# A change to a kernel

A Trainium2 kernel in raw Bass. Each change is traced through the code before it is run; then its result is given, and at the end why.

## The inputs

From the reference program:

~~~python
D_MODEL = 2048
BATCH = 1
SEQ = 256
DEPTH = 1
MEM_LEN = 256
MEM_HEADS = 4
MEM_HEAD_DIM = D_MODEL // MEM_HEADS
SC_W = D_MODEL // 4
SC_K = 3
RW_HEAD_DIM = 64
RW_W = D_MODEL // 4
RW_HEADS = RW_W // RW_HEAD_DIM
RW_LORA_W = 96
RW_LORA_A = 96
RW_LORA_G = 256
RW_DECAY_SCALE = math.exp(-0.5)
RW_LN_EPS = 64e-5
RET_HEADS = 4
RET_DK = 128
RET_DV = 2 * RET_DK
RET_CHUNK = 128
RET_LN_EPS = 1e-5
NSA_HEADS = 8
NSA_KV_HEADS = 2
NSA_DH = 64
NSA_GROUP = NSA_HEADS // NSA_KV_HEADS
CMP_LEN = 32
CMP_STRIDE = 16
CMP_HIDDEN = 256
SEL_BLOCK = 64
SEL_TOP = 16
WINDOW = 512
Q_BLOCK = 128
FFN_DIM = 5632
FFN_K = 3
ROPE_THETA = 10000.0
EPS = 1e-6
N_BRANCH = 4
SC_SIZES = (SC_W, SC_W, SC_W)
RW_SIZES = (RW_W, RW_W, RW_W, RW_LORA_W, RW_LORA_A, RW_LORA_G)
RET_SIZES = (RET_HEADS * RET_DK, RET_HEADS * RET_DK, RET_HEADS * RET_DV, RET_HEADS * RET_DV)
NSA_SIZES = (NSA_HEADS * NSA_DH,) + (NSA_KV_HEADS * NSA_DH,) * 6 + (NSA_HEADS * 3,)
GATE_SIZES = (D_MODEL,) * N_BRANCH
~~~

The reference program's inputs, by name, type and shape:

~~~text
x: float32 [1, 256, 2048]
mem: float32 [1, 256, 2048]
positions: int32 [1, 256]
ln_mix_pre: float32 [1, 2048]
ln_mix_post: float32 [1, 2048]
ln_mem_q: float32 [1, 2048]
ln_mem_kv: float32 [1, 2048]
ln_mem_post: float32 [1, 2048]
ln_ffn_pre: float32 [1, 2048]
ln_ffn_post: float32 [1, 2048]
w_in: float32 [1, 2048, 16088]
sc_conv: float32 [1, 3, 512]
rw_mu: float32 [1, 1984]
rw_w0: float32 [1, 512]
rw_w2: float32 [1, 96, 512]
rw_a0: float32 [1, 512]
rw_a2: float32 [1, 96, 512]
rw_g2: float32 [1, 256, 512]
rw_k_k: float32 [1, 512]
rw_k_a: float32 [1, 512]
rw_r_k: float32 [1, 8, 64]
rw_lnx_g: float32 [1, 512]
rw_lnx_b: float32 [1, 512]
nsa_cmp_pos: float32 [1, 2, 32, 64]
nsa_cmp_w1: float32 [1, 2, 2048, 256]
nsa_cmp_w2: float32 [1, 2, 256, 64]
w_branch: float32 [1, 2560, 2048]
w_out: float32 [1, 2048, 2048]
mem_wq: float32 [1, 2048, 2048]
mem_wkv: float32 [1, 2048, 4096]
mem_wo: float32 [1, 2048, 2048]
ffn_w_up: float32 [1, 2048, 11264]
ffn_conv_w: float32 [1, 3, 11264]
ffn_conv_b: float32 [1, 11264]
ffn_w_down: float32 [1, 5632, 2048]
~~~

## The kernel

This version passes the check below. Parts that the changes do not touch are left out, as marked.

~~~python
import math
from contextlib import ExitStack
import numpy as np
import concourse.bass as bass
from concourse import mybir
D = 2048
T = 256
P = 128
KT = D // P
MEM_HEADS, MEM_DH = 4, 512
RW_TILES, RW_CH = 4, 64
NCH = T // RW_CH
# ... lines 13 to 15 left out
NCMP = (T - 32) // 16 + 1
# ... lines 17 to 23 left out
def constant_columns():
    p = np.arange(P)
    i = np.arange(P)[None, :]
    cols = {}
# ... lines 28 to 31 left out
    cols["rot128"] = rot
    rot = np.zeros((P, P))
# ... lines 34 to 36 left out
    cols["rot64"] = rot
    cols["ones64"] = (p[:, None] // 64 == i // 64).astype(float)
    cols["ones128"] = np.ones((P, P))
    for g in range(2):
        cols[f"dup{g}"] = (p[:, None] == 64 * g + i % 64).astype(float)
    s, t = (p % 64)[:, None], np.arange(64)[None, :]
    cols["strict"] = (s < t).astype(float)
    cols["incl"] = (s <= t).astype(float)
    for n in range(6):
        b = 1 << n
# ... lines 47 to 52 stand in the diff
    cols["cmp_neg"] = np.where(seen, 0.0, NEG)
    cols["cmp_seen"] = seen.astype(float)
    cols["inv_ret"] = (1.0 / 10000.0 ** np.linspace(0.0, 1.0, 64))[p % 64][:, None]
    cols["inv_nsa"] = (10000.0 ** (-np.arange(0, 64, 2) / 64.0))[p % 32][:, None]
    return cols
def decay_table():
    d = np.arange(T)[None, :] - np.arange(P)[:, None]
    out = []
    for h in range(RET_HEADS):
        lg = math.log(1.0 - 2.0 ** (-5.0 - h))
        dec = np.where(d >= 0, np.exp(np.maximum(d, 0) * lg), 0.0) * 128 ** -0.5
        out += [dec, dec[:, :P]]
    return np.concatenate(out, 1).astype(np.float32)
def build_constants():
    cols = constant_columns()
    at, out = {}, 0
    for k, v in cols.items():
        at[k] = (out, v.shape[1])
        out += v.shape[1]
    return np.concatenate([v for v in cols.values()], 1).astype(np.float32), at
# ... lines 73 to 76 left out
VEC_AT = {}
for _n, _c in VEC:
    VEC_AT[_n] = (sum(c for _, c in VEC[:len(VEC_AT)]), _c)
NVEC = sum(c for _, c in VEC)
GROUPS, GROUP_CHUNKS = 4, 21
MIX = ([("rw", i) for i in (4, 5, 6, 7, 0, 1, 2, 3, 8, 9, 10, 11)] + [("zw", 0), ("za", 0), ("rw", 12), ("rw", 13)]
       + [("sc", i) for i in range(12)] + [("kv", i) for i in range(6)] + [("cmp", i) for i in range(4)]
       + [("q", i) for i in range(4)]
       + [("rq", i) for i in range(4)] + [("rk", i) for i in range(4)] + [("rv", i) for i in range(8)]
       + [("rg", i) for i in range(8)])
M_GATES = len(MIX)
for _g in range(GROUPS):
    MIX += [("gate", 16 * _g + i) for i in range(16)] + [("br", 5 * _g + i) for i in range(5)]
NMIX = len(MIX)
# ... lines 91 to 97 stand in the diff
          (14, 16, P, ("rw", 13)))
SCALED = [("shift", 0), ("shift", 1), ("shift", 2), ("shift", 3), ("shift", 4), ("sc", 0), ("sc", 1), ("sc", 2), ("sc", 3),
          ("kv", 0), ("kv", 1), ("q", 0), ("rq", 0), ("rk", 0), ("rg", 0), ("rg", 1)]
SCALED = {key: n + 1 for n, key in enumerate(SCALED)}
def split_at(m, h):
    return 2 * m + h + 1 if m >= 2 else 2 * h + m + 1
M_WOUT = NMIX
# ... lines 105 to 119 left out
def program(nc, A, const_dram, decay_dram, const_at, out):
    f32, i32 = mybir.dt.float32, mybir.dt.int32
    ALU, ACT, AX = mybir.AluOpType, mybir.ActivationFunctionType, mybir.AxisListType
    MUL, ADD, SUB, MAX, MIN = ALU.mult, ALU.add, ALU.subtract, ALU.max, ALU.min
    ctx = ExitStack()
    with ctx:
        def sb(name, shape, dt=f32):
            return ctx.enter_context(nc.sbuf_tensor(name, shape, dt))
        sems = {}
        def sem(name):
            if name not in sems:
                sems[name] = ctx.enter_context(nc.semaphore(name))
            return sems[name]
# ... lines 133 to 145 left out
        def partr(a, *dims):
            return part(a, *dims, dt=mybir.dt.float32r)
        raw = part(0, 2, 2, 8, P)
        wsplit = [partr(8192, 2, 8, P), partr(10240, 2, 8, P), partr(4096, 2, 8, P), partr(6144, 2, 8, P)]
        H = partr(12288, KT, 2 * T)
        trig = part(20480, 2, 2, T)
        cross = part(21504, 2, T)
        gsig = part(22016, T)
        arena = part(22272, 27600)
        def cc(name):
            a, n = const_at[name]
            return cst[:, a:a + n]
        def vv(name, i=0, n=1, rows=P):
            a, _ = VEC_AT[name]
            return vec[0:rows, a + i:a + i + n]
        def slab(a, n, t=None):
            ap = arena[:, a:a + n]
            return ap if t is None else ap.rearrange("p (i t) -> p i t", t=t)
        bank = ctx.enter_context(nc.psum_tensor("bank", [P, 2, 512], f32))
        big = bank[:, :, 0:T]
        sm = ctx.enter_context(nc.psum_tensor("sm", [P, 6, 512], f32))
        A0 = 22272
# ... lines 168 to 170 left out
        posf, posi = slab(23056, 256), part(A0 + 23312, T, dt=i32)
        zp = slab(0, 4112, 257)
        Z = slab(4112, 4096, T)
        sA = [slab(1024 * i, 1024) for i in range(4)]
        sB = [slab(8208 + 1024 * i, 1024) for i in range(4)]
        QR = slab(12304, 2048).rearrange("p (g two t) -> p g two t", two=2, t=64)
        sD = [slab(14352 + 1024 * i, 1024) for i in range(2)]
        sE = [slab(16400 + 1024 * i, 1024) for i in range(3)]
        scb = slab(19472, 1536).rearrange("p (b s t) -> p b s t", b=2, t=T)
        sct = slab(21008, 256)
        kvr = slab(21264, 1536, T)
        qn = slab(23056, 1024, T)
        kx = slab(24080, 2048).rearrange("p (b g h t) -> p b g h t", b=2, g=2, h=2)
        lora = slab(24080, 2048, 512)
        obr_sc = slab(26128, 1024, T)
        cw2k, cw2v = slab(27152, 256, P), slab(27408, 128, 64)
        vtok = slab(6160, 512).rearrange("p (b s c) -> p b s c", b=2, s=2)
# ... lines 188 to 194 stand in the diff
        sig, cs, dW = sA[0:3]
        aa = slab(21264, 1024)
        gl, kk, tmp, bonus = sB
        Bd, Cd = sD
        Zr, Zk, Zv, Zl = [slab(4112 + 1024 * i, 1024) for i in range(4)]
# ... lines 200 to 207 left out
        hidK = small[:, 80:140].rearrange("p (k c) -> p k c", k=2)
# ... lines 209 to 220 left out
        rv = slab(12304, 2048).rearrange("p (s c) -> p s c", s=2)
# ... lines 222 to 254 left out
        def y_done(quad, n):
            return (sem("half_used"), 2 * (M_DOWN + 11 * quad + 10) + 2) if n else (sem("y_mm"), quad + 1)
        block = ctx.enter_context(nc.Block())
        @block.sync
        def _(sp):
            def load_x(q):
                sp.dma_start(xT[:, 4 * q:4 * q + 4, :], A["xT"][:, 4 * q:4 * q + 4, :]).then_inc(sem(f"x_loaded{q}"), 16)
            hl, split = [sem(f"half_loaded{i}") for i in range(4)], sem("lo_done")
            def load(m, w, at):
                cols = w.shape[1]
# ... lines 265 to 299 left out
            for j in range(KT):
                load(M_WOUT + j, A["w_out"][j], one)
                if j == 1:
                    sp.wait_ge(sem("half_used"), 2 * (M_WOUT - 3) + 2)
                    sp.dma_start(memn, A["memT"]).then_inc(sem("mem_loaded"), 16)
                if j == 3:
                    sp.wait_ge(sem("half_used"), 2 * (M_WOUT - 3) + 2)
# ... lines 307 to 322 left out
        def _(pe):
            outd, half_used, lo_done = sem("chunk_out"), sem("half_used"), sem("lo_done")
            def columns_of(pair, s):
                return bank[:, s, :] if pair == 0 else sm[:, 2 * pair - 2 + s, :]
            def token_half(n, h, s, x, k0, dst, first, last):
                w = wsplit[(2 * n + h) % 4].rearrange("p l k c -> p l (k c)").rearrange("p l (k c) -> p l k c", c=4 * P)
                pe.wait_ge(lo_done, 2 * n + h + 1)
                for j in range(2):
                    k = k0 + 2 * h + j
                    xh, xl = x[:, k, s * P:(s + 1) * P], x[:, k, T + s * P:T + (s + 1) * P]
                    pe.matmul(dst, xh, w[:, 0, j, :], start=first and h == 0 and j == 0, stop=False,
                              skip_group_check=True)
                    pe.matmul(dst, xh, w[:, 1, j, :], start=False, stop=False, skip_group_check=True)
                    mm = pe.matmul(dst, xl, w[:, 0, j, :], start=False, stop=last and h == 1 and j == 1,
                                   skip_group_check=True)
                return mm
            def retention_values(n, step):
# ... lines 340 to 345 left out
                for h, s in order:
                    if c == 0 and h == 0:
                        pe.wait_ge(outd, first - 1 + 4 * quad + s)
                    mm = token_half(n, h, s, H, 4 * c, bank[:, s, :], c == 0, c == 3)
                    if s == 1:
                        mm.then_inc(half_used, 1)
                    elif c == 3 and h == 1:
                        mm.then_inc(sem("rv_first"), 1)
            def gate_half(n, h):
                g, i = divmod(MIX[n][1], 16)
                unit, c = divmod(i, 4)
                for s in range(2):
                    if c == 0 and h == 0:
                        if g == 0 and unit == 0:
                            pe.wait_ge(outd, M_GATES - 1 + s)
# ... lines 361 to 368 left out
                    mm = token_half(n, h, s, H, 4 * c, columns_of(unit, s), c == 0, c == 3)
                mm.then_inc(half_used, 1)
            def branch_half(n, h):
                g, b = divmod(MIX[n][1], 5)
# ... lines 373 to 379 left out
                mm.then_inc(half_used, 1)
            def merged_turned(g):
                pe.wait_ge(sem("merged"), g + 1)
                for k in range(4):
                    for s in range(2):
                        c = k % 2 * T + s * P
# ... lines 386 to 391 stand in the diff
                    retention_values(n, h)
                    return
                if what == "gate":
                    gate_half(n, h)
                    return
# ... lines 397 to 406 stand in the diff
                for term in ("high", "low") if h == 0 else ("low", "high"):
# ... lines 408 to 422 stand in the diff
                w = wsplit[2 * n + q // 2]
                for k in range(4 * q, 4 * q + 4):
                    pe.matmul(bank[:, n, :], w[:, 0, k % 8, :], H[:, k, :], start=k == 0, stop=False, skip_group_check=True)
            def first_low(n, h):
                pe.wait_ge(lo_done, split_at(n, h))
                for k in range(8 * h, 8 * h + 8):
                    mm = pe.matmul(bank[:, n, T:2 * T], wsplit[2 * n + h][:, 1, k % 8, :], H[:, k, 0:T], start=False,
                                   stop=h == 1 and k == 15, skip_group_check=True)
                return mm
            at_half = [4]
            def go(n, h=0):
                while at_half[0] < 2 * n + h:
                    mix_half(*divmod(at_half[0], 2))
                    at_half[0] += 1
            def sumsq(src, need, first, done, tiles=KT):
                for k in range(tiles):
# ... lines 439 to 564 left out
            def nsa_dup():
                pe.wait_ge(sem("scaled"), SCALED["kv", 0])
# ... lines 567 to 570 left out
                mm.then_inc(sem("nsa_dup_mm"), 1)
            def nsa_rot_k():
                pe.wait_ge(sem("scaled"), SCALED["kv", 1])
# ... lines 574 to 591 left out
            def nsa_cmp_out():
                pe.wait_ge(sem("nsa_hid"), 1)
# ... lines 594 to 604 left out
            def nsa_rot_kc():
                pe.wait_ge(sem("nsa_ready"), 2)
                pe.matmul(sm[:, 4, 64:94], cc("rot64"), kc0, start=True, stop=True).then_inc(sem("nsa_rope_mm"), 1)
# ... lines 608 to 647 left out
            def unit_pv(u):
# ... lines 649 to 656 left out
                for h in range(2):
# ... lines 658 to 660 left out
                    mm = pe.matmul(sm[r, 4 + q % 2, P:T], vtok[:, b, 1, 64 * g:64 * g + 64],
                                   pT[:, 512 + h * P:512 + (h + 1) * P], start=False, stop=False,
                                   skip_group_check=True)
                if b == 1:
                    mm = pe.matmul(sm[:, 4 + q % 2, 0:T], vcx[:, g, :], pcT[:, q, :], start=False, stop=True,
                                   skip_group_check=True)
# ... lines 667 to 695 left out
            for q in range(4):
# ... lines 697 to 699 left out
                if q == 1:
                    first_low(0, 0).then_inc(half_used, 1)
            first_low(0, 1).then_inc(half_used, 1)
            first_low(1, 0).then_inc(half_used, 1)
            first_low(1, 1).then_inc(half_used, 1)
# ... lines 705 to 769 left out
            rw_chunk_b(2)
            go(37, 1)
            rw_chunk_c(2)
            go(38)
# ... lines 774 to 779 stand in the diff
            nsa_cmp_out()
            go(40)
            rw_mean()
            go(40, 1)
# ... lines 784 to 825 left out
            def low_products(m, h, at, x, k0, n, dst, stop):
                pe.wait_ge(lo_done, at(2, 2 * m + h + 1))
# ... lines 828 to 832 left out
            def products(m, at, x0, k0, n0, x1, k1, n1, dst, start=True, stop=True, split=None):
# ... lines 834 to 836 left out
                low_products(m, 0, at, x0, k0, n0, dst, False).then_inc(half_used, 1)
# ... lines 838 to 840 left out
                high_products(m, 1, at, x1, k1, n1, dst, False, stop).then_inc(half_used, 1)
# ... lines 842 to 847 left out
            def quarter(m, q, x):
                w, o, b = wsplit[(2 * m + q // 2) % 4], q % 2 * 4, bank[:, m % 2, :]
                pe.wait_ge(lo_done, 2 * m + q // 2 + 1)
# ... lines 851 to 856 left out
            def two_chunks(m, x, ready, base, between):
                pe.wait_ge(prod_out, m - R_OFF - 1)
                pe.wait_ge(ready, base + 2)
                half(m, 0, x, start=True).then_inc(half_used, 1)
# ... lines 861 to 868 left out
                quarter(m, 3, x).then_inc(half_used, 1)
                quarter(m + 1, 3, x).then_inc(half_used, 2)
# ... lines 871 to 874 left out
            def y_norm(value):
                pe.wait_ge(sem("y_acc"), value)
                pe.matmul(sm[:, 5, 0:T], cc("ones128"), acc, start=True, stop=True).then_inc(sem("norm_mm"), 1)
# ... lines 878 to 890 left out
            def values_half(quad, c, h, s):
# ... lines 892 to 895 left out
                pe.wait_ge(lo_done, 2 * m + h + 1)
# ... lines 897 to 903 left out
                if s != V_FIRST:
                    mm.then_inc(half_used, 1)
# ... lines 906 to 958 left out
            pe.matmul(sm[:, 5, 0:T], cc("ones128"), sq[:, 1, :], start=False, stop=True).then_inc(sem("norm_mm"), 1)
            for q in range(4):
                pe.wait_ge(sem("stream_split"), 12 + q + 1)
                for c in range(2):
# ... lines 963 to 965 left out
                    if q % 2 == 0:
                        pe.wait_ge(lo_done, 2 * m + q // 2 + 1)
                    w = wsplit[(2 * m + q // 2) % 4]
                    for k in range(4 * q, 4 * q + 4):
                        pe.matmul(bank[:, m % 2, :], w[:, 0, k % 8, :], X1[:, k, :], start=k == 0, stop=False,
                                  skip_group_check=True)
# ... lines 972 to 974 left out
                    if q == 1 and c == 0:
                        mm.then_inc(half_used, 1)
                    elif q == 3:
                        mm.then_inc(half_used, 1 + c)
# ... lines 979 to 986 left out
            def down_half(quad, c, h, s):
# ... lines 988 to 999 left out
                pe.wait_ge(lo_done, 2 * m + h + 1)
# ... lines 1001 to 1006 left out
                if s != FIRST:
                    mm.then_inc(half_used, 1)
# ... lines 1009 to 1023 left out
        def _(act):
            outd = sem("chunk_out")
            act.sem_inc(sem("prod_out"), 2)
            act.dma_start(vec[:, :], A["vec"]).then_inc(sem("gains_loaded"), 16)
            cp, idt = ACT.Copy, ACT.Identity
# ... lines 1029 to 1035 left out
            half_loaded, half_used = [sem(f"half_loaded{i}") for i in range(4)], sem("half_used")
            one = lambda k, v: v
            def high(m, h, at, n=8):
                act.wait_ge(half_loaded[2 * (m % 2) + h], at(8, 16 * (m // 2 + 1)))
                if m >= 2:
                    act.wait_ge(half_used, at(2, 2 * m + h - 3))
                act.activation(wsplit[(2 * m + h) % 4][:, 0, 0:n, :], raw[:, m % 2, h, 0:n, :], cp)                    .then_inc(sem("hi_done"), 1)
            def x_high(q):
                act.wait_ge(sem(f"x_loaded{q}"), 16)
                for k in range(4 * q, 4 * q + 4):
                    act.activation(H[:, k, 0:T], xT[:, k, :], cp, scale=vv("ln_mix_pre", k)).then_inc(sem("hsplit_high"), 1)
# ... lines 1047 to 1053 left out
            x_high(3)
            for q in range(4):
                act.activation(sq0[:, 4 * q:4 * q + 4, :], xT[:, 4 * q:4 * q + 4, :], ACT.Square) \
                   .then_inc(sem("x_sq"), 1)
# ... lines 1058 to 1064 stand in the diff
                    g, unit = i // 16, i // 4 % 4
                    if g == 0 and unit == 3:
                        act.wait_ge(sem("obr_split"), 1)
                    elif unit == 0:
                        act.wait_ge(sem("merged"), g)
                    for s in range(2):
                        z = bank[:, s, :] if unit == 0 else sm[:, 2 * unit - 2 + s, :]
# ... lines 1072 to 1082 stand in the diff
                    k, z = divmod(at_half[0], 2)
                    at_half[0] += 1
                    if z == 0:
                        if k:
                            high(k + 1, 1, one)
                    else:
                        high(k + 2, 0, one)
                        mix_cross(k)
            def trig_sin():
                act.wait_ge(sem("trig_arg"), 1)
                act.activation(trig[:, :, :, :], trig[:, :, :, :], ACT.Sin).then_inc(sem("trig_ready"), 1)
            def rw_kk():
                act.wait_ge(sem("rw_mixed"), 1)
                for i in range(4):
                    mm = act.activation(s4(kk)[:, i, :], s4(Zk)[:, i, :], cp, scale=vv("rw_k_k", i))
# ... lines 1098 to 1125 left out
            def rw_gout():
                act.wait_ge(sem("rw_g_mm"), 1)
                act.activation(gl, sm[:, 0:2, :].rearrange("p b t -> p (b t)"), cp).then_inc(sem("rw_g_out"), 1)
            def wide(b, w=64):
                return sm[:, b:b + 2, :].rearrange("p b (g t) -> p (b g) t", t=w)
            def rw_v_out():
                act.wait_ge(sem("rw_s_mm"), 4)
                act.activation(g16(Vt), wide(2), cp).then_inc(sem("rw_v_out"), 1)
            def rw_c_out():
                act.wait_ge(sem("rw_s_mm"), 6)
                act.activation(g16(Ct), wide(2), cp).then_inc(sem("rw_s4_out"), 1)
# ... lines 1137 to 1139 left out
            def rw_rhs_out(c):
                act.wait_ge(sem("rw_rhs_mm"), c + 1)
                act.activation(q2(X0), quad(0, 0), cp).then_inc(sem("rw_rhs_out"), 1)
            def rw_y_out(c):
                act.wait_ge(sem("rw_y_mm"), c + 1)
                for b in range(2):
                    mm = act.activation(g16(Yc).rearrange("p (i c) t -> p i c t", c=4)[:, 2 * b:2 * b + 2, c, :],
                                        sm[:, b, 128:256].rearrange("p (j t) -> p j t", t=64), cp)
# ... lines 1148 to 1154 left out
            def nsa_kx():
                act.wait_ge(sem("zeroed"), 5)
                act.wait_ge(sem("nsa_dupk_mm"), 1)
                for h in range(2):
                    r = slice(64 * h, 64 * h + 64)
                    for b in range(2):
                        mm = act.activation(kx[r, b, :, h, :], sm[r, 4 + b, :].rearrange("p (g t) -> p g t", g=2), cp)
                mm.then_inc(sem("nsa_kx"), 1)
            def nsa_vt():
# ... lines 1164 to 1170 stand in the diff
                    mm = act.activation(vcx[r, :, 64 * h:64 * h + 64],
# ... lines 1172 to 1185 stand in the diff
            def nsa_pcT():
                act.wait_ge(sem("nsa_cmpT_mm"), 1)
                act.activation(pcT, sm[0:64, 4:6, :].rearrange("p b (q t) -> p (b q) t", t=T), cp) \
                   .then_inc(sem("nsa_pcT"), 1)
# ... lines 1190 to 1200 left out
            def unit_pT(u):
# ... lines 1202 to 1205 left out
                act.activation(pT[:, 512:768], sm[:, 3, 0:256], cp).then_inc(sem("nsa_pT"), 1)
                if u % 2 == 0 and u:
                    unit_o(u // 2 - 1)
            def unit_o(q):
                act.wait_ge(sem("nsa_pv_mm"), 2 * q + 2)
                act.activation(obr_nsa[:, q, :], sm[:, 4 + q % 2, 0:T], cp).then_inc(sem("nsa_o"), 1)
            def obr_high(src, n, x, name, need):
                act.wait_ge(sem(name), need)
                act.activation(X2[:, x:x + n, 0:T], src, cp).then_inc(sem("obr_high"), 1)
# ... lines 1215 to 1313 left out
            def cross_out(m, at, b):
                act.wait_ge(half_used, at(2, 2 * m + 2))
                act.activation(cross[:, b, :], bank[:, b, T:2 * T], cp).then_inc(sem("cross_out"), 1)
# ... lines 1317 to 1365 left out
            def turned(h):
                act.wait_ge(sem("ma_T_mm"), h + 1)
                act.activation(pmT[:, h % 2].rearrange("p s t -> p (s t)"), sm[:, 2, :], cp).then_inc(sem("ma_pT"), 1)
# ... lines 1369 to 1372 left out
            def values_out(quad, n):
# ... lines 1374 to 1376 left out
                else:
                    act.wait_ge(half_used, 2 * (M_MV + 4 * quad + 3) + 2)
# ... lines 1379 to 1402 left out
            def y_weighted(k):
                act.activation(yT[:, k, :], yT[:, k, :], cp, scale=vv("ln_mem_post", k)).then_inc(sem("y_weighted"), 1)
# ... lines 1405 to 1413 left out
            for q in range(4):
                act.wait_ge(sem("res_ready"), 4 + q + 1)
                for k in range(4 * q, 4 * q + 4):
                    act.activation(X1[:, k, 0:T], res[:, k, :], cp, scale=vv("ln_ffn_pre", k)).then_inc(sem("res_high"), 1)
                act.activation(msq[:, 4 * q:4 * q + 4, :], res[:, 4 * q:4 * q + 4, :], ACT.Square).then_inc(sem("res_sq"), 1)
            w2, b0 = VEC_AT["ffn_conv_w"][0] + 176, VEC_AT["ffn_conv_b"][0]
            def ffn_group(i, first, g, head):
                def inner_high(p):
                    act.wait_ge(sem("ffn_product"), i * PAIR_STEP + (2 * first + p + 1))
                    gt = slice(p, p + 1) if head else bass.ds(i * PAIR_STEP + p, 1)
                    act.activation(g[:, gt, 0:T], gtmp.unsqueeze(1), cp).then_inc(sem("g_high"), 1)
# ... lines 1425 to 1431 left out
                def gelu(p):
                    act.wait_ge(sem("ffn_tap"), at(2, 2 * (4 * first + 2 * p + 1)))
                    act.activation(ub[:, p % 2, 0, :], ub[:, p % 2, 0, :], ACT.Gelu_apprx_tanh).then_inc(sem("ffn_act"), 1)
# ... lines 1435 to 1474 left out
            def residual_scaled(n):
# ... lines 1476 to 1480 left out
                act.activation(x, x, cp, scale=root5c[:, s:s + 1]).then_inc(sem("res_T"), 1)
# ... lines 1482 to 1500 left out
        def _(pool):
# ... lines 1502 to 1508 left out
            pool.memset(kcx, 0.0).then_inc(sem("zeroed"), 1)
            pool.memset(zp[:, :, 0:1], 0.0).then_inc(sem("zeroed"), 1)
            pool.memset(seg, 1.0).then_inc(sem("zeroed"), 1)
            pool.wait_ge(sem("zeroed"), 3)
            pool.memset(g16(seg)[:, :, 0:1], 0.0).then_inc(sem("zeroed"), 1)
            def difference(m):
                a, b, rows, last = SHIFTS[m]
                pool.wait_ge(sem("scaled"), SCALED["shift", m])
                pool.tensor_tensor(Z[0:rows, a:b, :], zp[0:rows, a:b, 0:256], zp[0:rows, a:b, 1:257], SUB) \
# ... lines 1518 to 1525 left out
            link(pool.tensor_tensor(Bd, kk, aa, MUL))
            pool.wait_ge(sem("rw_exps"), 2)
            pool.tensor_tensor(Bd, Bd, cs, MUL)
            pool.wait_ge(sem("rw_cum"), 4)
# ... lines 1530 to 1535 stand in the diff
                pool.wait_ge(sem("scaled"), SCALED["sc", i])
                link(pool.tensor_tensor(c, c, x, MUL))
                link(pool.tensor_scalar(x, c, w[2], None, MUL))
                link(pool.tensor_scalar(t, c, w[1], None, MUL))
                link(pool.tensor_tensor(x[:, 1:], x[:, 1:], t[:, :T - 1], ADD))
                link(pool.tensor_scalar(t, c, w[0], None, MUL))
                link(pool.tensor_tensor(x[:, 2:], x[:, 2:], t[:, :T - 2], ADD))
                pool.tensor_tensor(obr_sc[:, i, :], x, b, MUL).then_inc(sem("sc_done"), 1)
            for i in range(4):
                short_conv(i)
            pool.wait_ge(sem("sc_done"), 4)
            pool.sem_inc(sem("branches"), 1)
            pool.wait_ge(sem("rw_s_mm"), 4)
            pool.memset(slab(6672, 256), 0.0).then_inc(sem("zeroed"), 1)
            pool.memset(vcx, 0.0).then_inc(sem("zeroed"), 1)
            pool.wait_ge(sem("nsa_hid"), 1)
            pool.tensor_copy(hidV[:, :, :, 1, :].rearrange("p k g c -> p (k g) c"),
                             hidV[:, :, :, 0, :].rearrange("p k g c -> p (k g) c")).then_inc(sem("nsa_hidV"), 1)
# ... lines 1554 to 1608 left out
        def _(dve):
# ... lines 1610 to 1621 left out
            def scaled_quarter(dst, src, q, name, done, n):
                for k in range(4 * q, 4 * q + 4):
                    mm = stt(dst[:, k, :], src[:, k, :], vv(name, k), rstd[:, :], MUL, MUL)
                mark(mm, done, n)
            one = lambda k, v: v
            def low(m, h, at, n=8):
                dve.wait_ge(sem("hi_done"), at(2, split_at(m, h)))
                w = wsplit[(2 * m + h) % 4]
                tt(w[:, 1, 0:n, :], raw[:, m % 2, h, 0:n, :], w[:, 0, 0:n, :].bitcast(f32), SUB).then_inc(sem("lo_done"), 1)
            def token_shift(m):
                a, b, rows, _ = SHIFTS[m]
                dve.wait_ge(sem("rw_diff"), m + 1)
                for i in range(a, b):
                    mm = stt(Z[0:rows, i, :], Z[0:rows, i, :], vv("rw_mu", i, rows=rows), zp[0:rows, i, 1:257], MUL, ADD)
# ... lines 1636 to 1642 stand in the diff
                        dve.wait_ge(sem("rw_y_mm"), NCH)
                    for s in range(2):
                        if s == 0:
                            dve.wait_ge(sem("rv_first"), i // 4 + 1)
                        else:
                            dve.wait_ge(sem("half_used"), 2 * n + 2)
                        ts(rv[:, s, i // 4 * 512:i // 4 * 512 + 512], bank[:, s, :], rcol[:, s:s + 1], None, MUL) \
                            .then_inc(sem("chunk_out"), 1 if s else 3)
                    return
                if what == "br":
                    branch_product(n)
                    return
                dve.wait_ge(sem("mix_cross"), CROSSED[n])
                rows, s, c = P, bank[:, n % 2, 0:T], cross[:, n % 2, :]
                if what == "rw":
                    d = zp[:, i if i < 12 else i + 2, 1:257]
                elif what == "zw":
                    d, rows = zp[:, 12, 1:257], 96
                elif what == "za":
                    d, rows = zp[:, 13, 1:257], 120
                elif what == "sc":
                    if i >= 6 and i % 3 == 0:
                        dve.wait_ge(sem("sc_done"), i // 3 - 1)
# ... lines 1666 to 1680 stand in the diff
                    d = rqk[:, i, :]
                elif what == "rk":
                    d = rqk[:, 4 + i, :]
                else:
# ... lines 1685 to 1687 left out
                tt(d[0:rows], s[0:rows], c[0:rows], ADD).then_inc(sem("chunk_out"), 1)
            def branch_product(n):
                g, b = divmod(MIX[n][1], 5)
                unit = BRANCH_OF[b]
                dve.wait_ge(sem("half_used"), 2 * n + 2)
                dve.wait_ge(sem("gate_out"), 8 * g + 2 * unit + 2)
                z = bank[:, :, :] if unit == 0 else sm[:, 2 * unit - 2:2 * unit, :]
# ... lines 1695 to 1698 left out
            def merged_low(g):
                dve.wait_ge(sem("stream_high"), g + 1)
                tt(X1[:, 4 * g:4 * g + 4, T:2 * T], sm[:, 4:6, :].rearrange("p b (k t) -> p (b k) t", t=T),
                   X1[:, 4 * g:4 * g + 4, 0:T].bitcast(f32), SUB).then_inc(sem("stream_split"), 1)
# ... lines 1703 to 1721 left out
            def scaled(key, last, x, n):
                dve.wait_ge(sem("chunk_out"), AT[last] + 1)
                tt(x, x, bc(rstd[0:x.shape[0], :], n), MUL).then_inc(sem("scaled"), 1)
            def scaled_shift(m):
                a, b, _, last = SHIFTS[m]
                if m == 3:
                    dve.wait_ge(sem("chunk_out"), AT[last] + 1)
# ... lines 1729 to 1809 left out
            dve.wait_ge(sem("zeroed"), 4)
# ... lines 1811 to 1869 left out
            def level2(n):
                dve.wait_ge(sem("rw_p2_mm"), 2 * n - 1)
                mm = tt(g16(Xm), g16(Xm), wide(2), SUB)
                if n < 5:
                    dve.wait_ge(sem("rw_p2_mm"), 2 * n)
                    mm = tt(g16(Zm), g16(Zm), wide(0), SUB)
                mark(mm, "rw_x_ready", n + 1)
            def nsa_blocks(kv):
                dve.wait_ge(sem("nsa_dup_mm"), 1)
                src = sm[:, 4 + kv, :].rearrange("p (g c l o) -> p g c l o", g=2, l=8, o=2)
                for o in range(2):
                    r = slice(64 * o, 64 * o + 64)
                    for hi in range(2):
                        for g in range(2):
                            pos = vv("cmp_pos", 16 * kv + 8 * hi, 8)[r]
                            mm = tt(blk[r, kv, 8 * hi:8 * hi + 8, g, :],
                                    src[r, g, hi:hi + NCMP, :, o].rearrange("p c l -> p l c"),
                                    bl(pos, NCMP), ADD)
# ... lines 1888 to 1895 stand in the diff
            q2 = lambda a: a.rearrange("p (b t) -> p b t", b=2)
            wc = WC.rearrange("p (i c) -> p i c", c=4)
            def state(c):
                dve.wait_ge(sem("rw_ds_mm"), c + 1)
# ... lines 1900 to 2123 left out
            def ma_low(h):
                s = slice(4 * h, 4 * h + 4)
                dve.wait_ge(sem("ma_o_high"), h + 1)
                tt(X2[:, s, T:2 * T], sm[:, 3:5, :].rearrange("p b (k t) -> p (b k) t", t=T),
                   X2[:, s, 0:T].bitcast(f32), SUB).then_inc(sem("ma_o"), 1)
            def add_cross(dst, number, b):
                dve.wait_ge(sem("cross_out"), number)
                tt(dst, bank[:, b:b + 1, 0:T], cross[:, b:b + 1, :], ADD).then_inc(sem("prod_out"), 1)
            def crossed(m):
                return m - R_OFF - 1 - (KT if m >= M_WQ else 0)
            def low_quarter(dst, src, q, need, first, done):
                s = slice(4 * q, 4 * q + 4)
                dve.wait_ge(sem(need), first + q)
                tt(dst[:, s, T:2 * T], src[:, s, :], dst[:, s, 0:T].bitcast(f32), SUB).then_inc(sem(done), 1)
# ... lines 2138 to 2286 left out
            def residual_turned(n):
                b, t = divmod(n, 4)
                dst = resT[32 * t:32 * t + 32].rearrange("p s (k b c) -> p b s k c", b=4, c=32)[:, b]
                src = res[32 * b:32 * b + 32].rearrange("p k (s t c) -> p t s k c", s=2, c=32)[:, t]
                dve.transpose(dst, src).then_inc(sem("res_turned"), 1)
# ... lines 2292 to 2329 left out
def tiles(w, m=P):
    k = w.shape[0] // P
    return w.reshape(k, P, w.shape[1] // m, m).transpose(2, 1, 0, 3).reshape(w.shape[1] // m, P, k * m)
# ... lines 2333 to 2337 left out
def layout(x):
# ... lines 2339 to 2342 left out
    a["xT"] = x["x"][0].T.reshape(KT, P, T).transpose(1, 0, 2)
    a["memT"] = x["mem"][0].T.reshape(KT, P, T).transpose(1, 0, 2)
    a["positions"] = x["positions"]
    a["w_rw"] = np.concatenate([tiles(w_in[:, RW:RW + 1536]), tiles(w_in[:, RW + 1728:RW + 1984])])
    za = np.concatenate([w_in[:, RW + 1632:RW + 1728], w_in[:, NSA + 1280:NSA + 1304], np.zeros((D, 8), np.float32)], 1)
    a["w_zwa"] = np.concatenate([tiles(w_in[:, RW + 1536:RW + 1664]), tiles(za)])
    sc = tiles(w_in[:, :1536])
    a["w_sc"] = sc.reshape(3, 4, P, -1).transpose(1, 0, 2, 3).reshape(12, P, -1)
    a["w_nq"] = tiles(w_in[:, NSA:NSA + 512])
    a["w_kv"] = tiles(w_in[:, NSA + 512:NSA + 1280])
    a["w_rq"] = tiles(w_in[:, RET:RET + 512])
    a["w_rk"] = tiles(w_in[:, RET + 512:RET + 1024])
    a["w_rv"] = wide(w_in[:, RET + 1024:RET + 2048])
    a["w_rg"] = tiles(w_in[:, RET + 2048:RET + 3072])
# ... lines 2357 to 2363 stand in the diff
    a["lora_g"] = x["rw_g2"][0].reshape(2, P, 512).transpose(1, 0, 2)
    a["w_out"], a["w_q"], a["w_o"] = [tiles(x[k][0]) for k in ("w_out", "mem_wq", "mem_wo")]
    a["w_mk"] = tiles(x["mem_wkv"][0][:, :D])
    a["w_mv"] = wide(x["mem_wkv"][0][:, D:])
    up = tiles(x["ffn_w_up"][0])
    a["w_up"] = up.reshape(2, FT, P, -1).transpose(1, 0, 2, 3).reshape(2 * FT, P, -1)
# ... lines 2370 to 2375 left out
    parts["rw_mu"] = columns(np.concatenate([mu[:1632], z(32), mu[1632:1728], z(32), mu[1728:]]))
    parts["cmp_pos"] = x["nsa_cmp_pos"][0].reshape(2, 16, P).transpose(2, 0, 1).reshape(P, 32)
    pair = lambda v: v.reshape(-1, 2, FT, P).transpose(3, 0, 2, 1).reshape(P, -1)
# ... lines 2379 to 2397 left out
~~~

## The check

Each version is built for the chip and then run in the instruction-level simulator with its race detector on. The run must end, and the outputs must be finite and agree with the reference within bounds. A version can fail by a data race, a semaphore race, a deadlock, NaN or inf, wrong values, a read of memory that it has not written, or a refusal by the build. The simulator fills memory that was never written with NaN and refuses most reads of bytes that still belong to an earlier tile. The race detector takes semaphore waits and drains, with what follows from them, as order. Queue order serves between TensorE's matmuls and transposes, except in the row-tile case below; on another engine it does not order a compute instruction's write after an earlier compute instruction's read, whatever the distance. It also counts as data races, when nothing orders them, two engines on one PSUM bank and 32-partition quadrant, reads included; two matmuls from different row tiles of one tiling mode into one bank and quadrant; and two Pool instructions in which different Q7 cores both read or both write the same 16 partitions, the cores being counted from each operand's start partition. A wait on an engine's compute instruction covers its earlier compute instructions. Most reads of SBUF or PSUM bytes last written under another tensor's name are refused, padding included.

## Change 1, to the kernel above

~~~diff
--- before.py
+++ after.py
@@ -47,6 +47,7 @@
         cols[f"up{n}"] = ((s // (2 * b) == t // (2 * b)) & (s // b % 2 == 0) & (t // b % 2 == 1)).astype(float)
     cols["low0"] = ((s // 2 == t // 2) & (s % 2 == 1) & (t % 2 == 0)).astype(float)
     cols["eye64"] = (s == t).astype(float)
+    cols["add30"] = ((p[:, None] % 30 == np.arange(30)[None, :]) & (p[:, None] < 60)).astype(float)
     cols["causal"] = np.where(i <= p[:, None], 0.0, NEG)
     c = np.arange(NCMP)[None, :]
     seen = np.concatenate([(16 * c + 31 <= 128 * k + p[:, None]) for k in range(2)], 1)
@@ -91,7 +92,7 @@
 AT = {}
 for _n, _c in enumerate(MIX):
     AT[_c] = _n
-CROSSED = [sum(what not in ("rv", "gate", "br") for what, _ in MIX[:n + 1]) for n in range(NMIX)]
+CROSSED = [sum(what not in ("rv", "gate", "br", "cmp") for what, _ in MIX[:n + 1]) for n in range(NMIX)]
 BRANCH_OF = (0, 1, 2, 2, 3)
 BRANCH_X = (8, 12, 0, 4, 16)
 SHIFTS = ((4, 8, P, ("rw", 7)), (0, 4, P, ("rw", 3)), (8, 12, P, ("rw", 11)), (12, 14, 96, ("za", 0)),
@@ -188,7 +189,10 @@
         hidV = slab(6672, 256).rearrange("p (k g h c) -> p k g h c", k=2, g=2, h=2)
         vcx = slab(6928, 256, P)[0:64]
         blk = slab(18448, 960).rearrange("p (k i g c) -> p k i g c", k=2, i=16, g=2)
-        blk2 = partr(A0 + 15376, 2, 3072)
+        blk2 = [partr(A0 + 19472, 1028), partr(A0 + 23040, 1028)]
+        blk_parts = [b[:, 0:960].rearrange("p (i l c) -> p i l c", i=16, l=2) for b in blk2]
+        blk_sum = blk.rearrange("p k i g c -> p k i (g c)")
+        hidY = [slab(20504, 512), slab(18448, 512)]
         decay = slab(16400, 1536, 384)
         s4 = lambda a: a.rearrange("p (i t) -> p i t", t=T)
         g16 = lambda a: a.rearrange("p (g t) -> p g t", t=64)
@@ -386,6 +390,28 @@
                         mm = pe.transpose(sm[:, 4 + k // 2, c:c + P], merged[:, s, (4 * g + k) * P:(4 * g + k + 1) * P],
                                           cc("ident"))
                 mm.then_inc(sem("merged_T"), 1)
+            def compressed(n, h):
+                kv, c = divmod(MIX[n][1], 2)
+                w = wsplit[(2 * n + h) % 4].rearrange("p l k c -> p l (k c)").rearrange("p l (k c) -> p l k c", c=2 * P)
+                if c == 0 and h == 0:
+                    pe.wait_ge(outd, AT["cmp", 0] - 1 + kv)
+                    pe.wait_ge(sem("zeroed"), 6)
+                    pe.wait_ge(sem("blk_low"), kv + 1)
+                pe.wait_ge(lo_done, 2 * n + h + 1)
+                for j in range(4):
+                    k = 8 * c + 4 * h + j
+                    mm = pe.matmul(bank[:, (AT["cmp", 0] + kv) % 2, :], blk2[kv][:, 60 * k:60 * k + P], w[:, :, j, :],
+                                   start=k == 0, stop=k == 15, skip_group_check=True)
+                mm.then_inc(half_used, 1)
+            def compressed_sums():
+                for kv in range(2):
+                    pe.wait_ge(outd, AT["cmp", 0] + 3 + kv)
+                    for t in range(2):
+                        for l in range(2):
+                            mm = pe.matmul(sm[:, 5, 256 + 60 * kv + 30 * t:286 + 60 * kv + 30 * t],
+                                           hidY[kv][:, 256 * l + P * t:256 * l + P * t + P], cc("add30"),
+                                           start=l == 0, stop=l == 1)
+                mm.then_inc(sem("nsa_dup_mm"), 1)
             def mix_half(n, h):
                 what = MIX[n][0]
                 if what == "rv":
@@ -397,10 +423,11 @@
                 if what == "br":
                     branch_half(n, h)
                     return
+                if what == "cmp":
+                    compressed(n, h)
+                    return
                 if h == 0 and n >= 2:
                     pe.wait_ge(outd, n - 1)
-                if h == 0 and what == "cmp":
-                    pe.wait_ge(sem("blk_low"), MIX[n][1] // 2 + 1)
                 b = bank[:, n % 2, :]
                 w = wsplit[(2 * n + h) % 4]
                 pe.wait_ge(sem("hi_done"), 2 * n + h + 1)
@@ -408,15 +435,12 @@
                     if term == "low":
                         pe.wait_ge(lo_done, 2 * n + h + 1)
                     for k in range(8):
-                        c = (MIX[n][1] // 2 * 16 + 8 * h + k) * 30
                         if term == "high":
-                            dst, x = (b[:, 0:60], blk2[:, :, c:c + 30]) if what == "cmp" else (b, H[:, 8 * h + k, :])
-                            mm = pe.matmul(dst, w[:, 0, k, :], x, start=h == 0 and k == 0, stop=h == 1 and k == 7,
+                            mm = pe.matmul(b, w[:, 0, k, :], H[:, 8 * h + k, :], start=h == 0 and k == 0,
+                                           stop=h == 1 and k == 7, skip_group_check=True)
+                        else:
+                            mm = pe.matmul(b[:, T:2 * T], w[:, 1, k, :], H[:, 8 * h + k, 0:T], start=False, stop=False,
                                            skip_group_check=True)
-                        else:
-                            dst, x = (b[:, 30:60], blk2[:, 0, c:c + 30]) if what == "cmp" \
-                                else (b[:, T:2 * T], H[:, 8 * h + k, 0:T])
-                            mm = pe.matmul(dst, w[:, 1, k, :], x, start=False, stop=False, skip_group_check=True)
                 mm.then_inc(half_used, 1)
             def first_high(n, q):
                 pe.wait_ge(sem("hi_done"), split_at(n, q // 2))
@@ -774,6 +798,7 @@
             rw_chunk_a(3)
             go(38, 1)
             rw_chunk_b(3)
+            compressed_sums()
             go(39)
             rw_chunk_c(3)
             go(39, 1)
@@ -1058,7 +1083,7 @@
             act.dma_start(cst[:, :], const_dram).then_inc(sem("consts_loaded"), 16)
             def mix_cross(n):
                 what, i = MIX[n]
-                if what in ("rv", "br") or what == "gate" and i % 4 < 3:
+                if what in ("rv", "br", "cmp") or what == "gate" and i % 4 < 3:
                     return
                 act.wait_ge(half_used, 2 * n + 2)
                 if what == "gate":
@@ -1072,11 +1097,7 @@
                         act.activation(gts[:, unit, s, :], z, ACT.Sigmoid, scale=rcol[:, s:s + 1]) \
                            .then_inc(sem("gate_out"), 1)
                     return
-                if what == "cmp":
-                    s, d = bank[:, n % 2, 30:60], cross[:, n % 2, 0:30]
-                else:
-                    s, d = bank[:, n % 2, T:2 * T], cross[:, n % 2, :]
-                act.activation(d, s, cp).then_inc(sem("mix_cross"), 1)
+                act.activation(cross[:, n % 2, :], bank[:, n % 2, T:2 * T], cp).then_inc(sem("mix_cross"), 1)
             at_half = [0]
             def go(n, h=0):
                 while at_half[0] < 2 * n + h:
@@ -1164,7 +1185,7 @@
                 act.wait_ge(sem("nsa_vtok_mm"), 1)
                 act.activation(vtok.rearrange("p b s c -> p (b s c)"), sm[:, 4, :], cp).then_inc(sem("nsa_vtok"), 1)
             def nsa_vcx():
-                act.wait_ge(sem("zeroed"), 7)
+                act.wait_ge(sem("zeroed"), 8)
                 act.wait_ge(sem("nsa_cmp_mm"), 2)
                 for h in range(2):
                     r = slice(32 * h, 32 * h + 32)
@@ -1172,14 +1193,18 @@
                                         sm[r, 5, 0:128].rearrange("p (g t) -> p g t", g=2), cp)
                 mm.then_inc(sem("nsa_vcx"), 1)
             def nsa_hid():
-                act.wait_ge(outd, AT[("cmp", 3)] + 1)
-                act.activation(hidK, hidK, ACT.Gelu_apprx_tanh)
-                v = hidV[:, :, :, 0, 0:NCMP]
-                act.activation(v, v, ACT.Gelu_apprx_tanh).then_inc(sem("nsa_hid"), 1)
+                act.wait_ge(sem("zeroed"), 8)
+                act.wait_ge(sem("nsa_dup_mm"), 2)
+                act.activation(hidK.rearrange("p k c -> p (k c)"), sm[:, 5, 256:316], ACT.Gelu_apprx_tanh)
+                for k in range(2):
+                    mm = act.activation(hidV[:, k, :, 0, 0:NCMP],
+                                        sm[:, 5, 316 + 30 * k:346 + 30 * k].rearrange("p (g c) -> p g c", g=2),
+                                        ACT.Gelu_apprx_tanh)
+                mm.then_inc(sem("nsa_hid"), 1)
             def blk_high(kv):
                 act.wait_ge(sem("nsa_blk"), kv + 1)
-                act.activation(blk2[:, 0, 480 * kv:480 * kv + 480], blk[:, kv].rearrange("p i g c -> p (i g c)"), cp) \
-                   .then_inc(sem("blk_high"), 1)
+                act.wait_ge(sem("sc_done"), 4)
+                act.activation(blk_parts[kv][:, :, 0, :], blk_sum[:, kv], cp).then_inc(sem("blk_high"), 1)
             def nsa_cmp_exp():
                 act.wait_ge(sem("nsa_cmp_arg"), 1)
                 act.activation(esc, esc, ACT.Exp, scale=NSA_SCALE).then_inc(sem("nsa_cmp_e"), 1)
@@ -1530,6 +1555,8 @@
             pool.tensor_tensor(Cd, Zk, cs, MUL).then_inc(sem("rw_bc"), 1)
             pool.wait_ge(sem("rw_g_mm"), 1)
             pool.memset(kx, 0.0).then_inc(sem("zeroed"), 1)
+            pool.wait_ge(sem("trig_arg"), 1)
+            pool.memset(slab(24000, 68), 0.0).then_inc(sem("zeroed"), 1)
             def short_conv(i):
                 b, c, x, t = [scb[:, i % 2, s, :] for s in range(3)] + [sct]
                 w = [vv("sc_conv", 4 * j + i) for j in range(3)]
@@ -1636,7 +1663,15 @@
                 mm.then_inc(sem("rw_mixed"), 1)
             def evict(n):
                 what, i = MIX[n]
-                if what == "gate" or what == "rv" and i % 4 < 3 or what == "br" and i % 5 == 2:
+                if what == "gate" or what == "rv" and i % 4 < 3 or what == "br" and i % 5 == 2 \
+                        or what == "cmp" and i % 2 == 0:
+                    return
+                if what == "cmp":
+                    kv = i // 2
+                    dve.wait_ge(sem("half_used"), 2 * n + 2)
+                    dve.wait_ge(sem("sc_done"), 4)
+                    dve.tensor_copy(hidY[kv], bank[:, (AT["cmp", 0] + kv) % 2, :])\
+                        .then_inc(sem("chunk_out"), 1 if kv else 3)
                     return
                 if what == "rv":
                     if i == 3:
@@ -1666,15 +1701,6 @@
                     d = scb[:, i // 3 % 2, i % 3, :]
                 elif what == "kv":
                     d = kvr[:, i, :]
-                elif what == "cmp":
-                    kv, ht = divmod(i, 2)
-                    if kv:
-                        dve.wait_ge(sem("zeroed"), 7)
-                    s, c = bank[:, n % 2, 0:30], cross[:, n % 2, 0:30]
-                    d = hidK[:, ht, :]
-                    if kv:
-                        s, c = [v.rearrange("p (g c) -> p g c", g=2) for v in (s, c)]
-                        d = hidV[:, ht, :, 0, 0:NCMP]
                 elif what == "q":
                     d = qn[:, i, :]
                 elif what == "rq":
@@ -1888,8 +1914,7 @@
                 mm.then_inc(sem("nsa_blk"), 1)
             def blk_low(kv):
                 dve.wait_ge(sem("blk_high"), kv + 1)
-                tt(blk2[:, 1, 480 * kv:480 * kv + 480], blk[:, kv].rearrange("p i g c -> p (i g c)"),
-                   blk2[:, 0, 480 * kv:480 * kv + 480].bitcast(f32), SUB).then_inc(sem("blk_low"), 1)
+                tt(blk_parts[kv][:, :, 1, :], blk_sum[:, kv], blk_parts[kv][:, :, 0, :].bitcast(f32), SUB).then_inc(sem("blk_low"), 1)
             def u_out(c):
                 dve.wait_ge(sem("rw_u_mm"), c + 1)
                 dve.tensor_copy(q2(U), sm[:, 2:4, 0:128]).then_inc(sem("rw_u_out"), 1)
@@ -2357,7 +2382,7 @@
     gates = np.stack([wide(w_in[:, GATE + j * D:GATE + (j + 1) * D]) for j in range(4)])
     a["w_gate"] = gates.reshape(4, 4, 4, P, 16 * P).transpose(1, 0, 2, 3, 4).reshape(64, P, 16 * P)
     a["w_br"] = wide(x["w_branch"][0])
-    a["w_cmp1"] = np.concatenate([tiles(x["nsa_cmp_w1"][0, k]) for k in range(2)])
+    a["w_cmp1"] = x["nsa_cmp_w1"][0].reshape(4, 8, P, 2 * P).transpose(0, 2, 1, 3).reshape(4, P, 16 * P)
     w2 = x["nsa_cmp_w2"][0].reshape(2, 2, P, 64).transpose(2, 0, 1, 3)
     a["w_cmp2"] = np.concatenate([np.concatenate([w2, w2], -1)[:, 0].reshape(P, 2 * P), w2[:, 1].reshape(P, P)], 1)
     a["lora_wa"] = np.stack([x["rw_w2"][0], x["rw_a2"][0]], 1)
~~~

### Trace

1. Hunks in order.
- Constants: new `add30` [128,30], row p<60 selects column p%30.
- `CROSSED` no longer counts "cmp".
- `blk2` becomes two float32r parts at arena 19472..20500 and 23040..24068; `blk_parts`, `blk_sum`; `hidY` at 20504..21016 and 18448..18960.
- PE `compressed`: `blk2` is stationary, `w[:, :, j, :]` moving, into `bank`; waits `outd`, `zeroed` 6, `blk_low`, `lo_done`.
- PE `compressed_sums`: matmuls into `sm[:, 5, 256:376]`, second increment of `nsa_dup_mm`; called before `go(39)`.
- `mix_half` dispatches "cmp"; old cmp operands removed.
- ACT: `mix_cross` skips cmp; `nsa_vcx` waits `zeroed` 8; `nsa_hid` reads PSUM bank `sm[:,5]`; `blk_high` waits `sc_done` 4.
- Pool: memset `slab(24000, 68)` after `trig_arg`, one more `zeroed` increment.
- DVE: `evict` copies `bank` to `hidY`, `chunk_out` +3 then +1; old cmp eviction removed; `blk_low` new views.
- Layout of `w_cmp1`.

2. Indices. MIX has 16 rw/zw/za entries, 12 sc (16..27), 6 kv (28..33), cmp 34..37, q 38..41. So `AT["cmp",0]` = 34; kv 0 uses bank 0, kv 1 bank 1.

3. Arithmetic. `w_cmp1` chunk 2kv+c holds k-tiles 8c..8c+7, each 256 wide. Half h has 1024 floats, four k-tiles of 256, so `k = 8c+4h+j` matches. The moving operand `w[:, :, j, :]` is 2×256 = 512 columns, one bank. `blk_parts` puts k-tile i at 60i: 30 high columns, 30 low. Output rows 0..29 are high products, rows 30..59 low, rows 60..127 come from later tiles' columns. `add30` sums rows p and p+30 and zeroes rows ≥60; l=0,1 adds the weight-high and weight-low halves. Result columns 256+60kv+30t: kv 0 gives 256:316 as (t, c), matching `hidK` "p (k c)"; kv 1 gives 316+30k. Values agree provided rows 60..127 are finite.

4. Are rows 60..127 finite? k=15 reads `blk2[kv][:, 900:1028]`; columns 960..1028 are not written by `blk_high`/`blk_low`. For kv 1 that is arena 24000..24068, the new memset, covered by `pe.wait_ge(sem("zeroed"), 6)`. For kv 0 it is 20432..20500, inside `scb` (19472..21008), b=1, s=0 (20240..20496) and s=1 start, written by the sc evictions with finite values. All are views of one allocation through `part`, so the name matches; `part` itself is left out.

5. The float32r operand. The stationary operand `blk2[kv]` is float32r, but its tail bytes were last written as float32 by the Pool memset (`slab`) and by DVE writes into `scb`. Does the build demand that a float32r matmul input be produced as float32r? The passing code writes low parts into float32r views throughout, and `wsplit` regions are reused. The Trainium skill does not say. This stays an open risk, not a finding.

6. `zeroed` counts. Pool: kcx 1, zp 2, seg 3, seg column 4, kx 5, new 6, hidV 7, vcx 8. Waits at 8 in `nsa_vcx` and `nsa_hid` cover both later memsets; `nsa_kx` at 5 is unchanged. The memset overlaps `posf` (23056..23312)? No: 24000 is beyond it, and `posi` ends at 23568. It lies in `qn` (23056..24080), written later. `lora` starts at 24080, untouched.

7. `blk2[1]` over `posf`/`posi` and `qn`. `blk_high(1)` writes 23040..24000. It waits `sc_done` 4, which follows the Pool wait on `trig_arg`, so the position reads are done. It also covers 23040..23056, just past `kvr` (ends 22800); `aa` ends 22288. `qn` is written by `evict(38)`, which waits `mix_cross` for chunk 38, after `half_used` 78, later in PE order than the reads of chunk 37. The Pool memset precedes through `zeroed` 6. Closed.

8. `blk2[0]` and `hidY[0]` over `scb`. Both writers wait `sc_done` 4, the last Pool instruction on `scb`; a wait covers earlier ones. `hidY[0]` 20504..21016 overlaps `sct` by 8, also Pool, also covered, and starts past `blk2[0]`'s end 20500. `hidY[1]` overwrites `blk` 18448..18960, read by ACT `blk_high` and DVE `blk_low`; `evict(37)` waits `half_used` 76, whose PE stream waited `blk_low` 2, which waited `blk_high` 2. Closed.

9. `chunk_out` counts. After evict 33 the value is 34. `compressed` kv 0 waits 33 (chunk 32, bank 0 free), kv 1 waits 34 (chunk 33, bank 1 free). `evict(35)` adds 3 → 37; `evict(37)` adds 1 → 38. Chunk 38 (bank 0) waits 37: `evict(35)` done. Chunk 39 (bank 1) waits 38. `compressed_sums` waits 37, 38. No printed wait targets 35 or 36; the same jump pattern is used for rv. The ACT `cross` reads of banks 0/1 for chunks 32, 33 precede their evictions.

10. PSUM engines on `bank`. `evict(35)` reads bank 0 after `half_used` 72 while PE writes bank 1; `evict(37)` reads bank 1 while PE writes bank 0. Different banks. `cross[:,0]` for chunk 38 is written by ACT after `half_used` 78, which follows `outd` 37, covering DVE's read in evict 32.

11. `sm[:, 5]` before `compressed_sums`. Earlier users include `nsa_blocks(1)` DVE reads (covered via `nsa_blk` → `blk_high` → `blk_low` 2 → PE) and `nsa_kx` ACT reads of `sm[r, 5]`. Is the ACT read ordered before the new write? `compressed_sums` waits only on `outd` 37/38; `go(38)` halves wait `hi_done` 77, 78 from ACT, which cover ACT instructions issued before those `high` calls. Where `nsa_kx` and the dupk matmuls stand in the ACT and PE orders is left out. The old code's `nsa_cmp_out` writes `sm[r,5,0:128]` only after `nsa_hid`, so the new write is about a chunk earlier than any printed bank-5 write. Conversely, PE writes to bank 5 between `compressed_sums` and the ACT read in `nsa_hid` (lines 774..779 region, `rw_chunk_c(3)`) are left out; the rw chunk code printed uses banks 0..3. `nsa_cmp_out` waits `nsa_hid` 1, closing the following write.

12. `nsa_dup_mm`. First increment in `nsa_dup`, second here, both on PE; `nsa_blocks` waits 1. Could the second be unordered with that wait? The second follows `blk_low` 2, which follows `nsa_blocks`' wait. Closed.

13. Accumulation in `compressed_sums`. Each group of two runs start then accumulate before the next start clears bank 5's bits; data of finished groups stays. No groups interleave. All use K=128, one row tile.

14. Deadlock. `compressed_sums` needs `evict(37)` on DVE, which needs `half_used` 76 and `sc_done` 4; chunk 39 needed `outd` 38 at the same place before. `zeroed` 6 comes before the short convolutions on Pool, after `rw_g_mm`. `blk_high` now waits `sc_done` 4, which needs `scaled` sc 3, from chunk 27; ACT's position of `blk_high(0)` is left out, but it follows kv chunks (28+). `nsa_hid` waits `nsa_dup_mm` 2, needing PE half 76 with `hi_done` 77 and `lo_done` 77; the placement of `nsa_hid` on ACT relative to `high(38,0)` is left out, though `high(38,0)` is issued at step k=36, before chunk 37's eviction.

15. Weighing. No printed line shows a certain fault. Open risks: float32-written tail bytes fed to a float32r matmul (build refusal), and bank 5 against unseen ACT/DVE readers (race). The riskiest new access is the tail read `blk2[1][:, 900:1028]`, closed by `pe.wait_ge(sem("zeroed"), 6)`. The forecast is a pass, with modest confidence.

Verdict before the run: it passes the check (chance of passing: 57 in 100).

### Result

The version read memory that it had not written, or went out of bounds.

~~~text
RuntimeError: Attempt to read data for sbuf tensor part12_60 (id: 22) accessed memory that's potentially conflicting with
  - part10_58 (line 144, 
~~~

## Trying a fix

The message says that a read under `part12_60` meets bytes held by `part10_58`; it is cut after line 144. Counting the printed `part` and `partr` calls from `raw`, the arena is the tenth, `posi` the eleventh and `blk2[0]` the twelfth, so these are likely arena and `blk2[0]`. `compressed` reads `blk2[kv][:, 60 * k:60 * k + P]`: k=14 ends at 968 and k=15 at 1028, but `blk_parts` covers only 0 to 960. The rest, arena 20432..20500, was last written through `scb`. `blk2[1]` has the same slip: `pool.memset(slab(24000, 68), 0.0)` writes its tail under the arena's name. A repair that keeps these reads has to supply finite tails under both `blk2` names before `blk_high` is raised. `blk_high` already waits for the old users and writes float32r, so it serves both.

~~~diff
--- before.py
+++ after.py
@@ -190,5 +190,5 @@
         vcx = slab(6928, 256, P)[0:64]
         blk = slab(18448, 960).rearrange("p (k i g c) -> p k i g c", k=2, i=16, g=2)
-        blk2 = [partr(A0 + 19472, 1028), partr(A0 + 23040, 1028)]
+        blk2 = [partr(A0 + 19472, 1032), partr(A0 + 23040, 1032)]
         blk_parts = [b[:, 0:960].rearrange("p (i l c) -> p i l c", i=16, l=2) for b in blk2]
         blk_sum = blk.rearrange("p k i g c -> p k i (g c)")
@@ -1205,4 +1205,5 @@
                 act.wait_ge(sem("nsa_blk"), kv + 1)
                 act.wait_ge(sem("sc_done"), 4)
+                act.activation(blk2[kv][:, 960:1032], slab(18448 + 480 * kv, 72), cp)
                 act.activation(blk_parts[kv][:, :, 0, :], blk_sum[:, kv], cp).then_inc(sem("blk_high"), 1)
             def nsa_cmp_exp():
~~~

Every column that `compressed` reads now has a writer under its own name, and `blk_low` carries the order to the matmuls. The source is finished, finite `blk` data; rows from 60 on meet zeros in `add30`. Width 1032 fills whole 32-byte units and ends at 20504 and 24072, clear of `hidY[0]` and 24080. No count moves, as the memset stays. The remaining risk is a race on `sm[:, 5]` with unprinted readers, so a pass is only moderately likely. Chance of passing: 70 in 100.

The patched version passed the check.

The run confirms that tails written under the `blk2` names are enough; the patched version was not run on a chip. `add30` still zeroes the tail rows, so the result is the same and only the check is quieted. No run tested the width 1032 alone. Writing the tails before `blk_high` is raised is one way and not a necessity: while the matmuls read them, the check needs them written under the `blk2` names and ordered before the matmuls. `pool.memset(slab(24000, 68), 0.0)` now serves no read, since `blk_high(1)` overwrites it; it and its count could go, though no run tested that. The Pool's wait on `trig_arg` in front of it orders `blk_high(1)`, through `sc_done`, after the position reads of the bytes it overwrites, but it is not the only order: `blk_high(1)` also waits for `nsa_blk` 2, which a later DVE compute instruction raises.

## Why change 1 failed

The deciding rule comes from the check's description: most reads of SBUF or PSUM bytes last written under another tensor's name are refused, padding included. Before the change the matmuls read only `blk2` columns that `blk_high` and `blk_low` had written.

By the code only the checker objects: the tails feed output rows 60..127, which `add30` multiplies by zero, and they hold finite `scb` values or zeros (not run on a chip).

The trace in hindsight. Step 4 found the bytes and closed wrongly: "All are views of one allocation through `part`, so the name matches; `part` itself is left out." It rested a closure on an unseen function, although the printed lines make `blk2` by `partr` calls of its own, apart from `arena`.

Step 4 also names only k=15; k=14 already reaches column 968. Step 5 misnames a last writer: arena 20496..20500 lies in the slot `c` of `short_conv(3)`, which the Pool wrote last, in `link(pool.tensor_tensor(c, c, x, MUL))`, and not the DVE. It was written through `arena` either way. Step 15's "closed by `pe.wait_ge(sem("zeroed"), 6)`" settles order, not name.

Steps 11 and 14 misplace two waits, without effect on the result. `go(38, 1)` stops after half 0 of chunk 38, so before `compressed_sums` the PE has waited for `hi_done` 77 but not 78, which comes in `go(39)`. Chunk 39's wait for `outd` 38 was not "at the same place before": it stood in `go(39, 1)`, after `rw_chunk_c(3)`, so `compressed_sums` makes the PE wait for it earlier. The patched version keeps both placements.

Of the open risks, step 5's was not what the run met. Step 11's `sm[:, 5]` accesses stand unchanged in the patched version, which passes.

To carry over. When a change overlays a new `part`/`partr` tensor on reused arena bytes and an operand window runs past the written columns, check that every byte read, padding included, was last written through that same tensor; a memset through a `slab` at the same address does not count for this checker.
